# A change to a kernel

A Trainium2 kernel in Tile. Each change is traced through the code before it is run; then its result is given, and at the end why.

## The inputs

From the reference program:

~~~python
D_MODEL = 1024
BATCH = 1
SEQ = 512
DEPTH = 1
GLA_HEADS = 4
GLA_DK = 128
GLA_DV = 128
GLA_RANK = 16
GLA_TAU = 16.0
GLA_CHUNK = 64
CONV_CH = D_MODEL // 2
CONV_K = 3
SWA_Q_HEADS = 8
SWA_KV_HEADS = 2
SWA_HEAD_DIM = 64
SWA_WINDOW = 128
D_FF = 2816
FFN_CONV_K = 3
N_BRANCH = 3
EPS = 1e-6
MIX_SIZES = (
    GLA_HEADS * GLA_DK,
    GLA_HEADS * GLA_DK,
    GLA_HEADS * GLA_DV,
    GLA_HEADS * GLA_DV,
    GLA_RANK,
    CONV_CH,
    CONV_CH,
    CONV_CH,
    SWA_Q_HEADS * SWA_HEAD_DIM,
    SWA_KV_HEADS * SWA_HEAD_DIM,
    SWA_KV_HEADS * SWA_HEAD_DIM,
    N_BRANCH * D_MODEL,
)
D_IN_TOTAL = sum(MIX_SIZES)
kernel_name = 'hybrid_gla_shortconv_swa_sink_block'
_drawn_inputs = setup_inputs
def setup_inputs(seed: int = 0) -> dict:
    key = jax.random.key(seed)
    ks = jax.random.split(key, 17)
    f32 = jnp.float32
    def nrm(k, shape, scale):
        return jax.random.normal(k, shape, f32) * scale
    return {
        'x': nrm(ks[0], (BATCH, SEQ, D_MODEL), 1.0),
        'g_mix': 1.0 + nrm(ks[1], (DEPTH, D_MODEL), 0.02),
        'w_in': nrm(ks[2], (DEPTH, D_MODEL, D_IN_TOTAL), D_MODEL ** -0.5),
        'gla_w_alpha': nrm(ks[3], (DEPTH, GLA_RANK, GLA_HEADS * GLA_DK), GLA_RANK ** -0.5),
        'gla_b_alpha': nrm(ks[4], (DEPTH, GLA_HEADS * GLA_DK), 0.02),
        'gla_norm_g': 1.0 + nrm(ks[5], (DEPTH, GLA_HEADS * GLA_DV), 0.02),
        'conv_w': nrm(ks[6], (DEPTH, CONV_K, CONV_CH), CONV_K ** -0.5),
        'swa_sinks': nrm(ks[7], (DEPTH, SWA_Q_HEADS), 0.5),
        'w_gla_o': nrm(ks[8], (DEPTH, GLA_HEADS * GLA_DV, D_MODEL), (GLA_HEADS * GLA_DV) ** -0.5),
        'w_conv_o': nrm(ks[9], (DEPTH, CONV_CH, D_MODEL), CONV_CH ** -0.5),
        'w_swa_o': nrm(ks[10], (DEPTH, SWA_Q_HEADS * SWA_HEAD_DIM, D_MODEL), (SWA_Q_HEADS * SWA_HEAD_DIM) ** -0.5),
        'w_o': nrm(ks[11], (DEPTH, D_MODEL, D_MODEL), D_MODEL ** -0.5),
        'g_ffn': 1.0 + nrm(ks[12], (DEPTH, D_MODEL), 0.02),
        'w_up': nrm(ks[13], (DEPTH, D_MODEL, 2 * D_FF), D_MODEL ** -0.5),
        'ffn_conv_w': nrm(ks[14], (DEPTH, FFN_CONV_K, 2 * D_FF), FFN_CONV_K ** -0.5),
        'w_down': nrm(ks[15], (DEPTH, D_FF, D_MODEL), D_FF ** -0.5),
        'g_final': 1.0 + nrm(ks[16], (D_MODEL,), 0.02),
    }
def setup_inputs(seed=0):
    import zlib
    import numpy as np
    out = dict(_drawn_inputs(seed))
    spreads = {}
    factors = {'gla_b_alpha': 8.0,
     'gla_norm_g': 8.0,
     'swa_sinks': 34.157,
     'g_ffn': 4.452,
     'g_final': 8.157}
    for name, (base, spread) in spreads.items():
        noise = np.random.default_rng([zlib.crc32(name.encode()), seed]).standard_normal(out[name].shape)
        drawn = base * np.exp(spread * noise) if base else spread * noise
        out[name] = __import__('jax').numpy.asarray(drawn.astype(out[name].dtype))
    for name, factor in factors.items():
        out[name] = (out[name] * factor).astype(out[name].dtype)
    return out
~~~

## The kernel

This version passes the check below.

~~~python
from contextlib import ExitStack
import concourse.bass as bass
import concourse.tile as tile
from concourse import mybir
from concourse._compat import with_exitstack
F32 = mybir.dt.float32
F32R = mybir.dt.float32r
U32 = mybir.dt.uint32
AF = mybir.ActivationFunctionType
ALU = mybir.AluOpType
AX = mybir.AxisListType
P = 128
S = 512
D = 1024
NT = S // P
KT = D // P
GH = 4
SH = 8
DFF = 2816
NFF = DFF // P
EPS = 1e-6
NSLOT = 45
GAP = 5
TAU = 16.0
FGAP = 3
LAG = 5
NCONST = 6 * P
GQ, GK, GV, GR, GA = 0, 512, 1024, 1536, 2048
CX, CB, CC = 2064, 2576, 3088
SQ, SK, GT = 3600, 4112, 4368
@with_exitstack
def trunk(ctx, tc, x, g_mix, w_in, w_alpha, b_alpha, norm_g, conv_w, sinks, w_gla, w_conv, w_swa,
          w_o, g_ffn, w_up, fconv_w, w_down, g_final, consts, out):
    nc = tc.nc
    mm = nc.tensor.matmul
    pc = ctx.enter_context(tc.tile_pool(name="pc", bufs=1))
    pw = ctx.enter_context(tc.tile_pool(name="pw", bufs=2))
    ph = ctx.enter_context(tc.tile_pool(name="ph", bufs=1))
    ps = ctx.enter_context(tc.tile_pool(name="ps", bufs=8, space=bass.MemoryType.PSUM))
    small = ctx.enter_context(tc.tile_pool(name="small", bufs=4))
    def bank():
        return ps.tile([P, 512], F32, tag="b", name="bank")
    class W:
        def __init__(self):
            self.todo, self.raw, self.done, self.pieces = [], [], [], []
            self.after, self.hold = (), False
        def add(self, *loads, n=2048):
            self.todo.append((loads, n))
        def load(self):
            loads, n = self.todo[len(self.raw)]
            raw = pw.tile([P, 2048], F32, tag="raw", name="raw", bufs=3)
            for dst, src in loads:
                nc.sync.dma_start(out=dst(raw), in_=src)
            self.raw.append(raw)
        def prepare(self):
            i = len(self.done)
            n = self.todo[i][1]
            hi = pw.tile([P, 2048], F32R, tag="whi", name="whi")
            lo = pw.tile([P, 2048], F32R, tag="wlo", name="wlo")
            self.done.append((hi, lo))
            for c in range(0, n, 1024):
                self.pieces.append((i, slice(c, min(n, c + 1024))))
        def behind(self):
            stack = ExitStack()
            for ins in self.after:
                stack.enter_context(tc.issue_after(ins.ins))
            return stack
        def piece(self):
            if self.pieces and not self.hold:
                i, c = self.pieces.pop(0)
                (hi, lo), raw = self.done[i], self.raw[i]
                with self.behind():
                    nc.scalar.copy(out=hi[:, c], in_=raw[:, c])
                    nc.vector.tensor_sub(out=lo[:, c], in0=raw[:, c], in1=hi[:, c].bitcast(F32))
        def take(self, i):
            while len(self.raw) < min(i + 3, len(self.todo)):
                self.load()
            while len(self.done) < min(i + 2, len(self.todo)):
                self.prepare()
            while self.pieces and self.pieces[0][0] <= i:
                self.piece()
            return self.done[i]
    w = W()
    at = {}
    side = []
    def tick():
        w.piece()
        for task in list(side):
            if next(task, side) is side:
                side.remove(task)
    def drain():
        while side:
            tick()
    def block(name, *loads, n=2048):
        at[name] = len(w.todo)
        w.add(*loads, n=n)
    def cols(src, c0, c, k0=0, kt=KT):
        k = src[k0 * P:(k0 + kt) * P, c0:c0 + c].rearrange("(k p) c -> p k c", p=P)
        return (lambda raw: raw[:, :kt * c].rearrange("p (k c) -> p k c", c=c)), k
    for i in range(2):
        for nm, c0 in (("gq", GQ), ("gk", GK)):
            block(f"{nm}{i}", *(
                ((lambda raw, j=j: raw[:, 1024 * j:1024 * j + 1024].rearrange("p (k c) -> p k c", c=P)),
                 w_in[:, c0 + j * P:c0 + j * P + P].rearrange("(k p) c -> p k c", p=P)) for j in range(2)
            ) if nm + str(i) == "gq0" else (cols(w_in, c0 + 256 * i, 256),))
    for i in range(2):
        block(f"gv{i}", cols(w_in, GV, 512, 4 * i, 4))
    for i in range(2):
        block(f"sq{i}", cols(w_in, SQ + 256 * i, 256))
    block("skv", cols(w_in, SK, 256))
    for i in range(2):
        for nm, c0 in (("cx", CX), ("cc", CC), ("cb", CB)):
            block(f"{nm}{i}", cols(w_in, c0 + 256 * i, 256))
    for i in range(2):
        block(f"gr{i}", cols(w_in, GR, 512, 4 * i, 4))
    for j in range(4):
        for b in range(3):
            block(f"gt{j}{b}", cols(w_in, GT + b * D + 256 * j, 256))
        block(
            f"ya{j}",
            (lambda raw: raw[:, :1024].rearrange("p (k c) -> p k c", c=256),
             w_gla[:, 256 * j:256 * j + 256].rearrange("(k p) c -> p k c", p=P)),
            (lambda raw: raw[:, 1024:].rearrange("p (k c) -> p k c", c=256),
             w_conv[:, 256 * j:256 * j + 256].rearrange("(k p) c -> p k c", p=P)),
        )
        block(
            f"yb{j}",
            (lambda raw: raw[0:64, :1024].rearrange("p (k c) -> p k c", c=256),
             w_swa[0:256, 256 * j:256 * j + 256].rearrange("(k p) c -> p k c", p=64)),
            (lambda raw: raw[64:128, :1024].rearrange("p (k c) -> p k c", c=256),
             w_swa[256:512, 256 * j:256 * j + 256].rearrange("(k p) c -> p k c", p=64)),
            n=1024,
        )
    for c in range(2):
        for i in range(2):
            block(f"wo{c}{i}", cols(w_o, 512 * c, 512, 4 * i, 4))
    for i in range(NFF // 2):
        block(f"ug{i}", cols(w_up, 256 * i, 256))
        block(f"uu{i}", cols(w_up, DFF + 256 * i, 256))
    DOWN = [(0, 2)] + [(2 + 4 * i, 4) for i in range(5)]
    for c in range(2):
        for i, (k0, kt) in enumerate(DOWN):
            block(f"wd{c}{i}", cols(w_down, 512 * c, 512, k0, kt), n=512 * kt)
    def by_channel(acc, hi, lo, xh, xl, kt=KT, n=slice(0, S)):
        todo = []
        for k in range(kt):
            todo += [(hi(k), xh(k)), (hi(k), xl(k))]
        todo += [(lo(k), xh(k)) for k in range(kt)]
        for i, (a, b) in enumerate(todo):
            mm(acc[:, n], a, b[:, n], start=i == 0, stop=i == len(todo) - 1)
            if i % 12 == 11:
                tick()
    def by_token(acc, xh, xl, hi, lo, kt, start, stop):
        for k in range(kt):
            mm(acc, xh(k), hi(k), start=start and k == 0, stop=False)
            mm(acc, xl(k), hi(k), start=False, stop=False)
        for k in range(kt):
            mm(acc, xh(k), lo(k), start=False, stop=stop and k == kt - 1)
        tick()
    def split(hi, lo, src):
        nc.scalar.copy(out=hi, in_=src)
        nc.vector.tensor_sub(out=lo, in0=src, in1=hi.bitcast(F32))
    def rstd_of(ss, n, tag, log=False):
        shape = list(ss.shape)
        v = small.tile(shape, F32, tag=tag + "v", name="v")
        r = small.tile(shape, F32, tag=tag + "r", name="r")
        t = small.tile(shape, F32, tag=tag + "t", name="t")
        nc.vector.tensor_scalar(out=v, in0=ss, scalar1=1.0 / n, scalar2=EPS, op0=ALU.mult, op1=ALU.add)
        if log:
            nc.scalar.activation(out=t, in_=v, func=AF.Ln)
            nc.scalar.activation(out=r, in_=t, func=AF.Exp, scale=-0.5)
        else:
            nc.scalar.activation(out=t, in_=v, func=AF.Sqrt)
            nc.vector.reciprocal(out=r, in_=t)
        u = small.tile(shape, F32, tag=tag + "u", name="u")
        nc.vector.tensor_mul(out=u, in0=r, in1=r)
        nc.vector.tensor_mul(out=u, in0=u, in1=v)
        nc.vector.tensor_scalar(out=u, in0=u, scalar1=-0.5, scalar2=1.5, op0=ALU.mult, op1=ALU.add)
        nc.vector.tensor_mul(out=r, in0=r, in1=u)
        return r
    def rstd_1(ss, e, n, tag, log=False):
        v = small.tile([P, 1], F32, tag=tag + "v", name="v")
        r = small.tile([P, 1], F32, tag=tag + "r", name="r")
        t = small.tile([P, 1], F32, tag=tag + "t", name="t")
        if log:
            nc.scalar.activation(out=t, in_=ss, func=AF.Ln, scale=1.0 / n, bias=e[0])
            rstd_1.last = nc.scalar.activation(out=r, in_=t, func=AF.Exp, scale=-0.5)
        else:
            nc.scalar.activation(out=t, in_=ss, func=AF.Sqrt, scale=1.0 / n, bias=e[0])
            nc.vector.reciprocal(out=r, in_=t)
        nc.vector.tensor_scalar(out=v, in0=ss, scalar1=-0.5 / n, scalar2=e[1], op0=ALU.mult, op1=ALU.add)
        nc.vector.tensor_scalar(out=v, in0=v, scalar1=r, scalar2=r, op0=ALU.mult, op1=ALU.mult)
        nc.vector.tensor_scalar(out=r, in0=v, scalar1=1.5, scalar2=r, op0=ALU.add, op1=ALU.mult)
        return r
    def rstd_part(ss, n, tag):
        e = small.tile([P, 2], F32, tag=tag + "e", name="e")
        nc.vector.tensor_scalar(out=e[:, 0:1], in0=ss, scalar1=1.0 / n, scalar2=EPS, op0=ALU.mult, op1=ALU.add)
        nc.vector.tensor_scalar_mul(e[:, 1:2], e[:, 0:1], -0.5)
        return e[:, 0:1], e[:, 1:2]
    zero = pc.tile([P, 256], F32, name="zero")
    nc.vector.memset(zero, 0.0)
    idle = bank()
    def warm(n):
        for _ in range(n):
            mm(idle[:, 0:256], zero[:, 0:P], zero, start=True, stop=True)
    warm(6)
    cm_S = ExitStack()
    pS = cm_S.enter_context(tc.tile_pool(name="pS", bufs=NSLOT, side="right"))
    cm_U = ExitStack()
    pU = cm_U.enter_context(tc.tile_pool(name="pU", bufs=1))
    def slot(dt=F32, name="s"):
        return pS.tile([P, 512], dt, tag="s", name=name)
    epsc = pc.tile([P, 2], F32, name="epsc")
    nc.vector.memset(epsc[:, 0:1], EPS)
    nc.vector.memset(epsc[:, 1:2], -0.5 * EPS)
    nc.scalar.preload_act_table_set("natural_log_exp_and_others")
    cst = pc.tile([P, NCONST], F32, name="cst")
    ident, mask, dist, after, after_t, upto_t = (cst[:, i * P:(i + 1) * P] for i in range(6))
    hs = [ph.tile([P, D], F32, name=f"h{t}") for t in range(NT)]
    rows = pc.tile([64, 3, P], F32, name="rows")
    grow = pc.tile([12, P], F32, name="grow")
    def load_x(t):
        nc.sync.dma_start(out=hs[t], in_=x[t * P:(t + 1) * P, :])
    load_x(0)
    load_x(1)
    nc.sync.dma_start(out=cst[:, 0:P], in_=consts[:, 0:P])
    nc.sync.dma_start(out=grow[0:8], in_=g_mix.rearrange("(j p) -> j p", p=P))
    nc.sync.dma_start(out=grow[8:12], in_=b_alpha.rearrange("(j p) -> j p", p=P))
    first, w.todo[0] = w.todo[0], (w.todo[0][0][:1], 2048)
    w.load()
    w.prepare()
    for t in (2, 3):
        load_x(t)
    for dst, src in first[0][1:]:
        nc.sync.dma_start(out=dst(w.raw[0]), in_=src)
    w.load()
    gaw_raw = slot(name="gaw_raw")[:, 0:128].rearrange("p (k c) -> p k c", c=16)
    nc.sync.dma_start(out=gaw_raw, in_=w_in[:, GA:GA + 16].rearrange("(k p) c -> p k c", p=P))
    wa_raw = slot(name="wa_raw")[0:96]
    for i in range(6):
        nc.sync.dma_start(out=wa_raw[16 * i:16 * i + 16], in_=w_alpha)
    nc.sync.dma_start(out=cst[:, P:NCONST], in_=consts[:, P:NCONST])
    w.load()
    nc.sync.dma_start(out=rows[0:44], in_=fconv_w.rearrange("t (j p) -> j t p", p=P))
    nc.sync.dma_start(out=rows[44:48], in_=conv_w.rearrange("t (j p) -> j t p", p=P))
    ng = slot(name="ng")
    nc.sync.dma_start(out=ng, in_=norm_g[None, :].to_broadcast([P, 512]))
    sk = pc.tile([P, SH], F32, name="sk")
    nc.sync.dma_start(out=sk, in_=sinks[None, :].to_broadcast([P, SH]))
    uh = pU.tile([P, KT, S], F32R, name="uh")
    ul = pU.tile([P, KT, S], F32R, name="ul")
    def x_norm(t):
        a = [slot(name="xn") for _ in range(2)]
        sq = pS.tile([P, D], mybir.dt.bfloat16, tag="s", name="sq")
        ss = small.tile([P, 1], F32, tag="xss", name="ss")
        nc.scalar.activation(out=sq, in_=hs[t], func=AF.Square, accum_out=ss)
        r = rstd_1(ss, (epsc[:, 0:1], epsc[:, 1:2]), D, "x", log=True)
        for i in range(2):
            x_norm.last = nc.vector.tensor_scalar_mul(a[i], hs[t][:, 512 * i:512 * i + 512], r)
        return a
    def x_transpose(t, a, tps):
        for k in range(KT):
            c = 256 * (k // 4) + P * (t % 2)
            nc.tensor.transpose(tps[k % 4][:, c:c + P], a[k // 4][:, k % 4 * P:k % 4 * P + P], ident)
    def x_split(two, tps):
        c = slice(256 * two, 256 * two + 256)
        for k in range(KT):
            tp = tps[k % 4][:, k // 4 * 256:k // 4 * 256 + 256]
            hi = nc.scalar.activation(out=uh[:, k, c], in_=tp, func=AF.Copy, scale=gmix[:, k:k + 1])
            lo = nc.vector.scalar_tensor_tensor(out=ul[:, k, c], in0=tp, scalar=gmix[:, k:k + 1],
                                                in1=uh[:, k, c].bitcast(F32), op0=ALU.mult, op1=ALU.subtract)
        return hi, lo
    def uhk(k):
        return uh[:, k, :]
    def ulk(k):
        return ul[:, k, :]
    def a_tile(name, j, n=slice(0, S), acc=None):
        if name == "gq0":
            hi, lo = (a.rearrange("p (j k c) -> p j k c", j=2, c=P)[:, j] for a in w.take(at[name]))
        else:
            hi, lo = (a.rearrange("p (k j c) -> p j k c", j=2, c=P)[:, j] for a in w.take(at[name]))
        acc = acc or bank()
        by_channel(acc, lambda k: hi[:, k], lambda k: lo[:, k], uhk, ulk, n=n)
        return acc
    def b_tiles(name):
        accs = [bank() for _ in range(NT)]
        for i in range(2):
            hi, lo = (a.rearrange("p (k c) -> p k c", c=512) for a in w.take(at[f"{name}{i}"]))
            for t in range(NT):
                tok = slice(t * P, (t + 1) * P)
                by_token(accs[t], lambda k: uh[:, 4 * i + k, tok], lambda k: ul[:, 4 * i + k, tok],
                         lambda k: hi[:, k, :], lambda k: lo[:, k, :], 4, i == 0, i == 1)
                if i:
                    yield t, accs[t]
    qs, ks = [None] * GH, [None] * GH
    def got_q(h, acc):
        qs[h] = slot(name="q")
        nc.scalar.activation(out=qs[h], in_=acc, func=AF.Copy, scale=float(P) ** -0.5)
    def got_k(h, acc):
        ks[h] = slot(name="k")
        nc.vector.tensor_copy(out=ks[h], in_=acc)
    gaws = [slot(F32R, name="gaw").rearrange("p (k c) -> p k c", c=P) for _ in range(2)]
    for gaw in gaws:
        nc.gpsimd.memset(gaw.bitcast(F32), 0.0)
    halves = [slice(0, 256), slice(256, 512)]
    pieces, w.pieces = w.pieces, []
    a0, a1 = x_norm(0), x_norm(1)
    tps = [bank() for _ in range(4)]
    x_transpose(0, a0, tps)
    cwp = bank()
    nc.tensor.transpose(cwp[:, 0:12], grow, ident[0:12, 0:12])
    gmix = pc.tile([P, 12], F32, name="gmix")
    nc.vector.tensor_copy(out=gmix, in_=cwp[:, 0:12])
    ba = gmix[:, 8:12]
    x_transpose(1, a1, tps)
    w.after = x_norm.last, rstd_1.last
    w.pieces = pieces[:1]
    w.piece()
    a2 = x_norm(2)
    w.after = x_split(0, tps)
    a3 = x_norm(3)
    acc0, acc1 = bank(), bank()
    tps = [bank() for _ in range(4)]
    w.hold = True
    a_tile("gq0", 0, halves[0], acc0)
    w.hold = False
    x_transpose(2, a2, tps)
    w.pieces = pieces[1:] + w.pieces
    w.piece()
    x_transpose(3, a3, tps)
    w.after = x_split(1, tps)
    a_tile("gq0", 1, halves[0], acc1)
    a_tile("gq0", 0, halves[1], acc0)
    got_q(0, acc0)
    a_tile("gq0", 1, halves[1], acc1)
    got_q(1, acc1)
    la = [None] * GH
    def log_a():
        wa = slot(F32R, name="wa")[0:96]
        with w.behind():
            for j, gaw in enumerate(gaws):
                raw = gaw_raw[:, 4 * j:4 * j + 4]
                for i in range(3):
                    nc.scalar.copy(out=gaw[:, :, 32 * i:32 * i + 16], in_=raw)
                for i in range(3):
                    nc.vector.tensor_sub(out=gaw[:, :, 32 * i + 16:32 * i + 32], in0=raw,
                                         in1=gaw[:, :, 32 * i:32 * i + 16].bitcast(F32))
            nc.scalar.copy(out=wa, in_=wa_raw)
            nc.vector.tensor_sub(out=wa[64:96], in0=wa_raw[64:96], in1=wa[64:96].bitcast(F32))
        w.after = ()
        yield
        gap = bank()
        for k in range(KT):
            mm(gap, gaws[k // 4][:, k % 4, :], uh[:, k, :], start=k == 0, stop=False)
            mm(gap, gaws[k // 4][:, k % 4, :], ul[:, k, :], start=False, stop=k == KT - 1)
        gl = slot(F32R, name="gl")[0:96]
        nc.scalar.copy(out=gl, in_=gap[0:96])
        nc.vector.tensor_sub(out=gl[32:64], in0=gap[32:64], in1=gl[32:64].bitcast(F32))
        yield
        yield
        for h in range(GH):
            g = bank()
            mm(g, wa[:, h * P:(h + 1) * P], gl, start=True, stop=True)
            e, z = slot(name="e"), slot(name="z")
            nc.scalar.activation(out=e, in_=g, func=AF.Abs, bias=ba[:, h:h + 1])
            nc.vector.tensor_scalar(out=z, in0=g, scalar1=ba[:, h:h + 1], scalar2=0.0, op0=ALU.add, op1=ALU.min)
            nc.scalar.activation(out=e, in_=e, func=AF.Exp, scale=-1.0)
            nc.scalar.activation(out=e, in_=e, func=AF.Ln, bias=1.0)
            yield
            nc.vector.tensor_sub(out=z, in0=z, in1=e)
            la[h] = z
    def running_sums(y, n):
        s = 1
        while s < n:
            g = y.rearrange("p (g s) -> p g s", s=2 * s)
            nc.vector.tensor_add(out=g[:, :, 2 * s - 1], in0=g[:, :, 2 * s - 1], in1=g[:, :, s - 1])
            s *= 2
        s = n // 4
        while s:
            g = y.rearrange("p (n g s) -> p n g s", s=2 * s, g=n // (2 * s))
            nc.vector.tensor_add(out=g[:, :, 1:, s - 1], in0=g[:, :, 1:, s - 1], in1=g[:, :, :-1, 2 * s - 1])
            s //= 2
    ATs, qIs, kTs, decs = [None] * GH, [None] * GH, [None] * GH, [None] * GH
    def factors(h):
        hc = slice(h * P, (h + 1) * P)
        ATs[h] = slot(name="AT")
        nc.gpsimd.memset(ATs[h], 0.0)
        B = la[h]
        running_sums(B, P)
        yield
        B8 = B.rearrange("p (c i) -> p c i", i=64)
        B4 = B.rearrange("p (n i) -> p n i", i=128)
        d1, d2, d3 = slot(name="d1"), slot(name="d2"), slot(name="d3")
        v8 = d1.rearrange("p (c i) -> p c i", i=64)
        d24 = d2.rearrange("p (n i) -> p n i", i=128)
        d34 = d3.rearrange("p (n i) -> p n i", i=128)
        nc.gpsimd.tensor_sub(out=d24, in0=B4, in1=B4[:, :, 127:128].to_broadcast([P, 4, 128]))
        nc.vector.tensor_sub(out=v8, in0=B8, in1=B8[:, :, 31:32].to_broadcast([P, 8, 64]))
        nc.vector.tensor_sub(out=d34, in0=B4, in1=B4[:, :, 63:64].to_broadcast([P, 4, 128]))
        yield
        E2 = slot(name="E2")
        nc.scalar.activation(out=E2, in_=d1, func=AF.Exp, scale=-1 / TAU)
        nc.scalar.activation(out=d1, in_=d1, func=AF.Exp, scale=1 / TAU)
        nc.scalar.activation(out=d34[:, :, 64:128], in_=d34[:, :, 64:128], func=AF.Exp, scale=1 / TAU)
        nc.scalar.activation(out=d34[:, :, 0:64], in_=d34[:, :, 0:64], func=AF.Exp, scale=-1 / TAU)
        yield
        nc.scalar.activation(out=d2, in_=d2, func=AF.Exp, scale=-1 / TAU)
        nc.scalar.activation(out=B, in_=B, func=AF.Exp, scale=1 / TAU)
        while qs[h] is None or ks[h] is None:
            yield
        q4 = qs[h].rearrange("p (n i) -> p n i", i=128)
        k4 = ks[h].rearrange("p (n i) -> p n i", i=128)
        nc.vector.tensor_mul(out=d1, in0=d1, in1=qs[h])
        nc.vector.tensor_mul(out=E2, in0=E2, in1=ks[h])
        nc.vector.tensor_mul(out=d34[:, :, 64:128], in0=d34[:, :, 64:128], in1=q4[:, :, 64:128])
        nc.vector.tensor_mul(out=d34[:, :, 0:64], in0=d34[:, :, 0:64], in1=k4[:, :, 0:64])
        yield
        decs[h] = small.tile([P, 4], F32, tag="dec", name="dec")
        nc.vector.tensor_copy(out=decs[h], in_=B4[:, :, 127])
        nc.gpsimd.tensor_mul(out=d2, in0=d2, in1=ks[h])
        nc.gpsimd.tensor_mul(out=B, in0=B, in1=qs[h])
        qIs[h] = B
        for _ in range(LAG):
            yield
        aps, xps = bank(), bank()
        for n in range(NT):
            c = slice(n * P, (n + 1) * P)
            mm(aps[:, c], E2[:, c], d1[:, c], start=True, stop=True)
        for n in range(NT):
            c = slice(n * P, (n + 1) * P)
            mm(xps[64 * (n % 2):64 * (n % 2) + 64, n // 2 * P:n // 2 * P + P], d3[:, n * P:n * P + 64], d3[:, c],
               start=True, stop=True)
        yield
        AT4 = ATs[h].rearrange("p (n i) -> p n i", i=128)
        nc.vector.copy_predicated(AT4, mask.bitcast(U32)[:, None, :].to_broadcast([P, 4, P]),
                                  aps.rearrange("p (n i) -> p n i", i=128))
        for i in range(2):
            nc.scalar.copy(out=ATs[h][0:64].rearrange("p (m n i) -> p n m i", m=2, n=2)[:, i, :, 64:128],
                           in_=xps[64 * i:64 * i + 64, 0:256].rearrange("p (m i) -> p m i", m=2)[:, :, 64:128])
        kps = bank()
        for n in range(NT - 1):
            c = slice(n * P, (n + 1) * P)
            nc.tensor.transpose(kps[:, c], d2[:, c], ident)
        yield
        kTs[h] = slot(name="kT")
        nc.scalar.copy(out=kTs[h][:, 0:384], in_=kps[:, 0:384])
    def all_factors():
        for h in range(GH):
            while la[h] is None:
                yield
            side.append(factors(h))
            for _ in range(FGAP):
                yield
    side += [log_a(), all_factors()]
    tick()
    for j in range(2):
        got_k(j, a_tile("gk0", j))
    for j in range(2):
        got_q(2 + j, a_tile("gq1", j))
    for j in range(2):
        got_k(2 + j, a_tile("gk1", j))
    cwp = bank()
    for t in range(3):
        nc.tensor.transpose(cwp[:, 64 * t:64 * t + 48], rows[0:48, t, :], ident[0:48, 0:48])
    cw = pc.tile([P, 3, 48], F32, name="cw")
    nc.vector.tensor_copy(out=cw, in_=cwp[:, 0:192].rearrange("p (t j) -> p t j", t=3)[:, :, 0:48])
    vs = []
    for t, acc in b_tiles("gv"):
        v = slot(name="v")
        nc.scalar.copy(out=v, in_=acc)
        vs.append(v)
    Os = [None] * NT
    def normed(n, O):
        sq = slot(name="osq")
        nc.scalar.activation(out=sq, in_=O, func=AF.Square)
        yield
        ss = small.tile([P, GH], F32, tag="oss", name="oss")
        nc.vector.reduce_sum(ss, sq.rearrange("p (h v) -> p h v", h=GH), axis=AX.X)
        r = rstd_of(ss, P, "o", log=True)
        yield
        O4 = O.rearrange("p (h v) -> p h v", h=GH)
        nc.vector.tensor_mul(out=O4, in0=O4, in1=r[:, :, None].to_broadcast([P, GH, P]))
        nc.gpsimd.tensor_mul(out=O, in0=O, in1=ng)
        Os[n] = O
    def states():
        while None in kTs:
            yield
        St = None
        for n in range(NT):
            c = slice(n * P, (n + 1) * P)
            ops = bank()
            for h in range(GH):
                hc = slice(h * P, (h + 1) * P)
                mm(ops[:, hc], ATs[h][:, c], vs[n][:, hc], start=True, stop=n == 0)
                if n:
                    mm(ops[:, hc], qIs[h][:, c], St[:, hc], start=False, stop=True)
            if n < NT - 1:
                sps = bank()
                for h in range(GH):
                    hc = slice(h * P, (h + 1) * P)
                    mm(sps[:, hc], kTs[h][:, c], vs[n][:, hc], start=True, stop=True)
            yield
            if n < NT - 1:
                Sn = slot(name="St")
                if n == 0:
                    nc.vector.tensor_copy(out=Sn, in_=sps)
                else:
                    for h in range(GH):
                        hc = slice(h * P, (h + 1) * P)
                        nc.vector.scalar_tensor_tensor(out=Sn[:, hc], in0=St[:, hc], scalar=decs[h][:, n:n + 1],
                                                       in1=sps[:, hc], op0=ALU.mult, op1=ALU.add)
                St = Sn
            O = slot(name="O")
            nc.scalar.copy(out=O, in_=ops)
            side.append(normed(n, O))
            yield
    side.append(states())
    lower, upper = slice(0, 64), slice(64, 128)
    sqs = []
    for t in range(4):
        acc = a_tile(f"sq{t // 2}", t % 2)
        for a, b in ((lower, upper), (upper, lower)):
            q = slot(F32R, name="sq")
            nc.scalar.activation(out=q[a], in_=acc[a], func=AF.Copy, scale=0.125)
            nc.vector.scalar_tensor_tensor(out=q[b], in0=acc[a], scalar=0.125, in1=q[a].bitcast(F32),
                                           op0=ALU.mult, op1=ALU.subtract)
            sqs.append(q)
    acc = a_tile("skv", 0)
    skh, skl = ([slot(F32R, name=name) for _ in range(2)] for name in ("skh", "skl"))
    for g, a in enumerate((lower, upper)):
        for b in (lower, upper):
            nc.scalar.copy(out=skh[g][b], in_=acc[a])
        for b in (lower, upper):
            nc.vector.tensor_sub(out=skl[g][b], in0=acc[a], in1=skh[g][a].bitcast(F32))
    acc = a_tile("skv", 1)
    svT = slot(name="svT")
    nc.vector.tensor_copy(out=svT, in_=acc)
    bias = [slot(name="bias") for _ in range(2)]
    for h in range(SH):
        nc.gpsimd.tensor_scalar_mul(bias[h // 4][:, h % 4 * P:h % 4 * P + P], dist, 2.0 ** -(h + 1))
    osh = [slot(F32R, name="osh") for _ in range(4)]
    osl = [slot(F32R, name="osl") for _ in range(4)]
    sv = slot(name="sv")
    def values():
        vps = bank()
        for t in range(NT):
            c = slice(t * P, (t + 1) * P)
            nc.tensor.transpose(vps[:, c], svT[:, c], ident)
        yield
        nc.vector.tensor_copy(out=sv, in_=vps)
    none = pc.tile([P, P], F32, name="none")
    nc.gpsimd.memset(none, -1e30)
    def window(n):
        c = slice(n * P, (n + 1) * P)
        kc = slice(n * P - P, n * P + P) if n else slice(0, 256)
        cur = slice(P, 2 * P) if n else slice(0, P)
        mx = small.tile([P, SH], F32, tag="mx", name="mx")
        sb = [None] * SH
        def scores(pr):
            sps = [bank() for _ in range(2)]
            for i in range(2):
                for g in range(2):
                    rg = upper if i else lower
                    q = sqs[4 * g + 2 * pr + i]
                    s_ = sps[i][:, 256 * g:256 * g + 256]
                    mm(s_, q[:, c], skh[g][:, kc], start=True, stop=False)
                    mm(s_, q[rg, c], skl[g][rg, kc], start=False, stop=True)
            return sps
        def biased(pr, sps):
            for i in range(2):
                s = slot(name="sc")[:, 0:256].rearrange("p (g j) -> p g j", g=2)
                ps2 = sps[i].rearrange("p (g j) -> p g j", g=2)
                nc.scalar.copy(out=s, in_=ps2[:, :, cur])
                nc.vector.copy_predicated(s, after.bitcast(U32)[:, None, :].to_broadcast([P, 2, P]),
                                          ps2[:, :, 0:P] if n else none[:, None, :].to_broadcast([P, 2, P]))
                for g in range(2):
                    h = 4 * g + 2 * pr + i
                    nc.vector.tensor_tensor_reduce(out=s[:, g, :], in0=s[:, g, :],
                                                   in1=bias[g][:, h % 4 * P:h % 4 * P + P], scale=1.0, scalar=-3e38,
                                                   op0=ALU.add, op1=ALU.max, accum_out=mx[:, h:h + 1])
                    sb[h] = s[:, g, :]
        s0 = scores(0)
        yield
        s1 = scores(1)
        biased(0, s0)
        yield
        biased(1, s1)
        nm = small.tile([P, SH], F32, tag="nm", name="nm")
        nc.vector.tensor_max(out=mx, in0=mx, in1=sk)
        nc.vector.tensor_scalar_mul(nm, mx, -1.0)
        es = small.tile([P, SH], F32, tag="es", name="es")
        nc.vector.tensor_add(out=es, in0=sk, in1=nm)
        yield
        nc.scalar.activation(out=es, in_=es, func=AF.Exp)
        rs = small.tile([P, SH], F32, tag="rs", name="rs")
        for h in range(SH):
            nc.scalar.activation(out=sb[h], in_=sb[h], func=AF.Exp, bias=nm[:, h:h + 1], accum_out=rs[:, h:h + 1])
        yield
        yield
        nc.vector.tensor_add(out=rs, in0=rs, in1=es)
        nc.vector.reciprocal(out=rs, in_=rs)
        for h in range(SH):
            nc.vector.tensor_scalar_mul(sb[h], sb[h], rs[:, h:h + 1])
        yield
        kts = range(0 if n else 1, 2)
        pts, pps = {}, []
        for g in range(2):
            pps.append(bank())
            for i in range(4):
                nc.tensor.transpose(pps[g][:, i * P:(i + 1) * P], sb[4 * g + i], ident)
        yield
        for kt in kts:
            for g in range(2):
                pts[kt, g] = slot(name="pt")
                nc.vector.tensor_mul(out=pts[kt, g].rearrange("p (i q) -> p i q", i=4),
                                     in0=pps[g].rearrange("p (i q) -> p i q", i=4),
                                     in1=(upto_t if kt else after_t)[:, None, :].to_broadcast([P, 4, P]))
        yield
        ops = bank()
        for kt in kts:
            for g in range(2):
                t = n - 1 + kt
                mm(ops[64 * g:64 * g + 64, :], sv[:, t * P + 64 * g:t * P + 64 * g + 64], pts[kt, g],
                   start=kt == kts[0], stop=kt == 1)
        yield
        for i in range(4):
            split(osh[i][:, c], osl[i][:, c], ops[:, i * P:(i + 1) * P])
    def windows():
        for n in range(NT):
            side.append(window(n))
            for _ in range(GAP):
                yield
    side.append(values())
    side.append(windows())
    def conv3(acc, cwj, name):
        y = slot2(name=name)
        nc.scalar.activation(out=y, in_=acc, func=AF.Copy, scale=cw[:, 2, cwj:cwj + 1])
        nc.vector.scalar_tensor_tensor(out=y[:, 1:], in0=acc[:, :S - 1], scalar=cw[:, 1, cwj:cwj + 1],
                                       in1=y[:, 1:], op0=ALU.mult, op1=ALU.add)
        nc.vector.scalar_tensor_tensor(out=y[:, 2:], in0=acc[:, :S - 2], scalar=cw[:, 0, cwj:cwj + 1],
                                       in1=y[:, 2:], op0=ALU.mult, op1=ALU.add)
        return y
    slot2 = slot
    och, ocl = [], []
    for i in range(2):
        xs_ = []
        for j in range(2):
            acc = a_tile(f"cx{i}", j)
            a = slot(name="cx")
            nc.scalar.copy(out=a, in_=acc)
            xs_.append(a)
        ys = []
        for j in range(2):
            acc = a_tile(f"cc{i}", j)
            nc.vector.tensor_mul(out=xs_[j], in0=acc, in1=xs_[j])
            ys.append(conv3(xs_[j], 44 + 2 * i + j, "cy"))
        for j in range(2):
            acc = a_tile(f"cb{i}", j)
            nc.vector.tensor_mul(out=ys[j], in0=acc, in1=ys[j])
            hi, lo = slot(F32R, name="och"), slot(F32R, name="ocl")
            split(hi, lo, ys[j])
            och.append(hi)
            ocl.append(lo)
    ogh = [slot(F32R, name="ogh") for _ in range(4)]
    ogl = [slot(F32R, name="ogl") for _ in range(4)]
    def gated(t, acc):
        c = slice(t * P, (t + 1) * P)
        s = slot(name="sg")
        nc.scalar.activation(out=s, in_=acc, func=AF.Sigmoid)
        nc.vector.tensor_mul(out=s, in0=acc, in1=s)
        nc.vector.tensor_mul(out=s, in0=s, in1=Os[t])
        yield
        yield
        tp = bank()
        for h in range(GH):
            nc.tensor.transpose(tp[:, h * P:(h + 1) * P], s[:, h * P:(h + 1) * P], ident)
        yield
        for h in range(GH):
            split(ogh[h][:, c], ogl[h][:, c], tp[:, h * P:(h + 1) * P])
    for t, acc in b_tiles("gr"):
        side.append(gated(t, acc))
    mh, ml = [], []
    for j in range(4):
        gts = []
        for b in range(3):
            for i in range(2):
                acc = a_tile(f"gt{j}{b}", i)
                g = slot(name="g")
                nc.scalar.activation(out=g, in_=acc, func=AF.Sigmoid)
                gts.append(g)
        assert not side
        ya = [a.rearrange("p (b k c) -> p b k c", b=2, c=256) for a in w.take(at[f"ya{j}"])]
        for b, (xh, xl) in enumerate(((ogh, ogl), (och, ocl), (osh, osl))):
            if b == 2:
                yb = [a[:, :1024].rearrange("p (k c) -> p k c", c=256) for a in w.take(at[f"yb{j}"])]
            hi, lo = (ya[0][:, b], ya[1][:, b]) if b < 2 else yb
            for i in range(2):
                c = slice(i * P, (i + 1) * P)
                acc = bank()
                by_channel(acc, lambda k: hi[:, k, c], lambda k: lo[:, k, c], lambda k: xh[k], lambda k: xl[k], 4)
                g = gts[2 * b + i]
                nc.vector.tensor_mul(out=g, in0=acc, in1=g)
                m = gts[i]
                if b == 1:
                    nc.gpsimd.tensor_add(out=m, in0=m, in1=g)
                if b == 2:
                    nc.vector.tensor_add(out=m, in0=m, in1=g)
                    hi_, lo_ = slot(F32R, name="mh"), slot(F32R, name="ml")
                    split(hi_, lo_, m)
                    mh.append(hi_)
                    ml.append(lo_)
    cm_U.close()
    pU = cm_U.enter_context(tc.tile_pool(name="pU2", bufs=1))
    uh = pU.tile([P, KT, S], F32R, name="uh2")
    ul = pU.tile([P, KT, S], F32R, name="ul2")
    gf = [slot(name="gf") for _ in range(2)]
    for i in range(2):
        nc.gpsimd.dma_start(out=gf[i], in_=g_ffn[None, 512 * i:512 * i + 512].to_broadcast([P, 512]))
    he = []
    hss = [small.tile([P, 2], F32, tag="hss", name="hss") for _ in range(NT)]
    def add_to_h(t, c, acc, ss, sq):
        cc = slice(512 * c, 512 * c + 512)
        nc.vector.tensor_add(out=hs[t][:, cc], in0=acc, in1=hs[t][:, cc])
        nc.scalar.activation(out=sq, in_=hs[t][:, cc], func=AF.Square, accum_out=ss[:, c:c + 1])
    def h_norm(t):
        r = rstd_1(hss[t][:, 1:2], he[t], D, "h")
        a = [slot(name="hn") for _ in range(2)]
        for i in range(2):
            nc.vector.scalar_tensor_tensor(out=a[i], in0=hs[t][:, 512 * i:512 * i + 512], scalar=r,
                                           in1=gf[i], op0=ALU.mult, op1=ALU.mult)
        return a
    def h_split(t, a):
        for i in range(2):
            tp = bank()
            for k in range(4):
                nc.tensor.transpose(tp[:, k * P:(k + 1) * P], a[i][:, k * P:(k + 1) * P], ident)
            tp4 = tp.rearrange("p (k t) -> p k t", k=4)
            c = slice(t * P, (t + 1) * P)
            split(uh[:, 4 * i:4 * i + 4, c], ul[:, 4 * i:4 * i + 4, c], tp4)
    def wo_part(accs, c, i, t):
        hi, lo = (a.rearrange("p (k c) -> p k c", c=512) for a in w.take(at[f"wo{c}{i}"]))
        tok = slice(t * P, (t + 1) * P)
        by_token(accs[t], lambda k: mh[4 * i + k][:, tok], lambda k: ml[4 * i + k][:, tok],
                 lambda k: hi[:, k, :], lambda k: lo[:, k, :], 4, i == 0, i == 1)
    accs = [bank() for _ in range(NT)]
    for i in range(2):
        for t in range(NT):
            wo_part(accs, 0, i, t)
            if i:
                add_to_h(t, 0, accs[t], hss[t], slot(name="hsq"))
                he.append(rstd_part(hss[t][:, 0:1], D, "h"))
    accs = [bank() for _ in range(NT)]
    hn = []
    for two in range(2):
        for i in range(2):
            for t in (2 * two, 2 * two + 1):
                wo_part(accs, 1, i, t)
                if i:
                    add_to_h(t, 1, accs[t], hss[t], slot(name="hsq"))
                    hn.append(h_norm(t))
                elif two:
                    h_split(t - 2, hn[t - 2])
    first3 = [("ug0", 0), ("ug0", 1), ("uu0", 0)]
    early = []
    for i, (name, j) in enumerate(first3):
        early.append(a_tile(name, j, halves[0]))
        if i:
            h_split(1 + i, hn[1 + i])
    cm_S.close()
    cm_F = ExitStack()
    pF = cm_F.enter_context(tc.tile_pool(name="pF", bufs=1, side="right"))
    def slot2(name="s"):
        return pF.tile([P, 512], F32, tag="t", name=name, bufs=22)
    gf = pF.tile([P, D], F32, name="gf")
    nc.gpsimd.dma_start(out=gf, in_=g_final[None, :].to_broadcast([P, D]))
    def up_tile(name, j):
        if early and (name, j) in first3:
            return a_tile(name, j, halves[1], early.pop(0))
        return a_tile(name, j)
    prods = []
    xs = [None] * len(DOWN)
    def split_prods(i):
        k0, kt = DOWN[i]
        xs[i] = [[], []]
        for k in range(kt):
            for part, name in zip(xs[i], ("xh", "xl")):
                part.append(pF.tile([P, 512], F32R, tag="t", name=name, bufs=22))
            split(xs[i][0][k], xs[i][1][k], prods[k0 + k])
            yield
    for i in range(NFF // 2):
        gs = []
        if i == NFF // 2 - 1:
            side.append(split_prods(0))
        for j in range(2):
            y = conv3(up_tile(f"ug{i}", j), 2 * i + j, "yg")
            nc.scalar.activation(out=y, in_=y, func=AF.Silu)
            gs.append(y)
        for j in range(2):
            y = conv3(up_tile(f"uu{i}", j), NFF + 2 * i + j, "yu")
            p = pF.tile([P, 512], F32, name=f"p{2 * i + j}")
            nc.vector.tensor_mul(out=p, in0=y, in1=gs[j])
            prods.append(p)
    ss2 = [small.tile([P, 2], F32, tag="fss", name="fss") for _ in range(NT)]
    def down_part(accs, c, i, t):
        kt = DOWN[i][1]
        hi, lo = (a[:, :512 * kt].rearrange("p (k c) -> p k c", c=512) for a in w.take(at[f"wd{c}{i}"]))
        tok = slice(t * P, (t + 1) * P)
        by_token(accs[t], lambda k: xs[i][0][k][:, tok], lambda k: xs[i][1][k][:, tok],
                 lambda k: hi[:, k, :], lambda k: lo[:, k, :], kt, i == 0, i == len(DOWN) - 1)
    last = len(DOWN) - 1
    fe = []
    for c in range(2):
        accs = [bank() for _ in range(NT)]
        for i in range(last + 1 if c == 0 else last - 1):
            drain()
            side.append(split_prods((i + 1) % len(DOWN)))
            for t in range(NT):
                down_part(accs, c, i, t)
                if i == last:
                    add_to_h(t, 0, accs[t], ss2[t], slot2(name="fsq"))
                    fe.append(rstd_part(ss2[t][:, 0:1], D, "f"))
                    nc.gpsimd.tensor_mul(out=hs[t][:, 0:512], in0=hs[t][:, 0:512], in1=gf[:, 0:512])
    drain()
    side.append(split_prods(last))
    for two in range(2):
        for i in (last - 1, last):
            for t in (2 * two, 2 * two + 1):
                down_part(accs, 1, i, t)
                if i == last:
                    add_to_h(t, 1, accs[t], ss2[t], slot2(name="fsq"))
                    r = rstd_1(ss2[t][:, 1:2], fe[t], D, "f")
                    nc.scalar.activation(out=hs[t][:, 0:512], in_=hs[t][:, 0:512], func=AF.Copy, scale=r)
                    nc.vector.scalar_tensor_tensor(out=hs[t][:, 512:], in0=hs[t][:, 512:], scalar=r,
                                                   in1=gf[:, 512:], op0=ALU.mult, op1=ALU.mult)
                    nc.sync.dma_start(out=out[t * P:(t + 1) * P, :], in_=hs[t])
            drain()
    cm_F.close()
    cm_U.close()
_INS = ["x", "g_mix", "w_in", "gla_w_alpha", "gla_b_alpha", "gla_norm_g", "conv_w", "swa_sinks", "w_gla_o",
        "w_conv_o", "w_swa_o", "w_o", "g_ffn", "w_up", "ffn_conv_w", "w_down", "g_final"]
def _constants():
    import numpy as np
    i = np.arange(P)
    ident = np.eye(P, dtype=np.float32)
    same = (i[:, None] // 64) == (i[None, :] // 64)
    mask = ((i[:, None] <= i[None, :]) & same).astype(np.float32)
    dist = -((i[:, None] - i[None, :]) % P).astype(np.float32)
    after = (i[None, :] > i[:, None]).astype(np.float32)
    return np.concatenate([ident, mask, dist, after, after.T, 1 - after.T], axis=1).astype(np.float32)
def kernel(**inputs):
    import numpy as np
    import concourse.bacc as bacc
    from concourse.bass_utils import run_bass_kernel_spmd
    nc = bacc.Bacc("TRN2", target_bir_lowering=False, num_devices=1)
    arrays, args = {}, []
    for name in _INS + ["consts"]:
        if name == "consts":
            a = _constants()
        else:
            a = np.ascontiguousarray(inputs[name])
            if name != "g_final":
                a = a[0]
        arrays[f"in_{name}"] = a
        args.append(nc.dram_tensor(f"in_{name}", a.shape, mybir.dt.from_np(a.dtype), kind="ExternalInput").ap())
    out = nc.dram_tensor("out", (S, D), F32, kind="ExternalOutput").ap()
    with tile.TileContext(nc, schedule_with_timeline_sim=True) as tc:
        trunk(tc, *args, out)
    r = run_bass_kernel_spmd(nc, [arrays], core_ids=[0])
    return r.results[0]["out"].reshape(1, S, D)
~~~

## The check

Each version is built for the chip and then run in the instruction-level simulator with its race detector on. The run must end, and the outputs must be finite and agree with the reference within bounds. A version can fail by a data race, a semaphore race, a deadlock, NaN or inf, wrong values, a read of memory that it has not written, or a refusal by the build. The simulator fills memory that was never written with NaN and refuses most reads of bytes that still belong to an earlier tile. Tile gives a tile its slot at its first write; tiles of one tag take their slots in the order in which the code first writes them, while other ready work may be reordered; a deadlock over slots is found when the kernel is built.

## Change 1, to the kernel above

~~~diff
--- before.py
+++ after.py
@@ -221,6 +221,7 @@
     grow = pc.tile([12, P], F32, name="grow")
     def load_x(t):
         nc.sync.dma_start(out=hs[t], in_=x[t * P:(t + 1) * P, :])
+    squares = pw.tile([P, 2 * D], F32, tag="raw", name="squares", bufs=3)
     load_x(0)
     load_x(1)
     nc.sync.dma_start(out=cst[:, 0:P], in_=consts[:, 0:P])
@@ -251,9 +252,8 @@
     ul = pU.tile([P, KT, S], F32R, name="ul")
     def x_norm(t):
         a = [slot(name="xn") for _ in range(2)]
-        sq = pS.tile([P, D], mybir.dt.bfloat16, tag="s", name="sq")
         ss = small.tile([P, 1], F32, tag="xss", name="ss")
-        nc.scalar.activation(out=sq, in_=hs[t], func=AF.Square, accum_out=ss)
+        nc.scalar.activation(out=squares[:, t % 2 * D:t % 2 * D + D], in_=hs[t], func=AF.Square, accum_out=ss)
         r = rstd_1(ss, (epsc[:, 0:1], epsc[:, 1:2]), D, "x", log=True)
         for i in range(2):
             x_norm.last = nc.vector.tensor_scalar_mul(a[i], hs[t][:, 512 * i:512 * i + 512], r)
~~~

### Trace

1. Hunk by hunk.
   - Hunk 1 adds `squares = pw.tile([P, 2 * D], F32, tag="raw", name="squares", bufs=3)`, before `load_x(0)`. It touches pool `pw`, tag `raw`, shape [128, 2048] fp32.
   - Hunk 2 removes the bf16 `sq` tile from `pS` tag `s`. The Square activation now writes `squares[:, t % 2 * D:t % 2 * D + D]`, with `accum_out=ss` unchanged.
   - No PSUM bank or explicit semaphore is touched.

2. Shape and legality. `2 * D` = 2048 columns, 8 KiB per partition, the same as `raw = pw.tile([P, 2048], F32, tag="raw", name="raw", bufs=3)`, so the tag's slots do not grow. For t = 0, 1, 2, 3 the columns are 0:1024, 1024:2048, 0:1024, 1024:2048, all in bounds. `hs[t]` is [128, 1024] fp32, and ScalarE writing fp32 to SBUF is legal. The values in `squares` are never read; only `ss` is used. The overwrite at t = 2 of t = 0's half is write after write on one engine, which Tile tracks. Nothing wrong here.

3. The removed `sq`. It was one allocation of tag `s` per `x_norm`: 1024 bf16 = 2 KiB, equal to a [128, 512] fp32 slot. Dropping four allocations only lessens pressure on the 45 slots, and no later line names `sq` from that function. Closed.

4. Which slot does `squares` get? The `tile()` call is early, but a slot is given at the first write. First writes of tag `raw`, in code order:
   - The first `w.load()`, after `first, w.todo[0] = ...`, writes raw[0] (first half of gq0); the loop `for dst, src in first[0][1:]` later fills its second half.
   - The second `w.load()` writes raw[1] (gk0).
   - The third `w.load()`, after the `cst[:, P:NCONST]` load, writes raw[2] (gq1).
   - Then `a0, a1 = x_norm(0), x_norm(1)` performs the Square with t = 0, the first write of `squares`.

   With `bufs=3`, `squares` is fourth and must wait for one of the three raw tiles to be released. The early `tile()` call does not reserve a slot.

5. Can raw[0] be released before that Square? A release depends on all accessors. `w.prepare()` queued two pieces for raw[0], columns 0:1024 and 1024:2048, and `pieces, w.pieces = w.pieces, []` sets them aside before `x_norm(0)`. The first is issued by `w.pieces = pieces[:1]` and `w.piece()`, after both norms, with `w.after = x_norm.last, rstd_1.last`. In `piece`, `with self.behind():` puts `nc.scalar.copy(out=hi[:, c], in_=raw[:, c])` behind `rstd_1.last`, the Exp of x_norm(1) on ScalarE, and the subtraction behind `x_norm.last` on VectorE.
   That Exp reads `t`, the Ln of `ss`, which is the accumulator output of the t = 1 Square. That Square writes `squares`, so it needs the slot too.

6. Could reordering of ready work move the piece earlier? The edge from `issue_after` forbids it: the copy is not ready until the Exp is issued. The second piece is later still: `w.pieces = pieces[1:] + w.pieces` comes after `w.after = x_split(0, tps)`, whose instructions read transposes of `a0` and `a1`, the products of the two norms. So raw[0]'s release requires x_norm(0) and x_norm(1) to have run.

7. Could raw[1] or raw[2] be freed instead? Their pieces arise only in `take`. `a_tile("gq0", 0, halves[0], acc0)` calls `take(0)`, which prepares raw[1] through `min(i + 2, ...)` = 2; these pieces sit behind raw[0]'s second piece in `w.pieces` and carry `w.after` from an `x_split`. Raw[2] is prepared at `take(1)`, for gk0, later still. Both depend on normalized x.

8. The cycle is therefore: Square(t = 0) waits for a raw slot; the slot waits for a release of raw[0], raw[1] or raw[2]; each release waits for split instructions; each of those waits for x_norm's results; those wait for the Square writes. In the old code the Square wrote `pS`, with 45 slots, so no such edge existed. No other release can break it, since only these four tiles hold or seek the tag at this point: raw[3] is loaded first at `take(1)`.

9. Weighing. Space, bounds and operands are sound. The slot cycle is certain on any schedule, and a deadlock over slots is found when the kernel is built, before any value could be wrong. The forecast is a deadlock at the first `x_norm(0)` write of `squares`.

Verdict before the run: it deadlocks (chance of passing: 3 in 100).

### Result

The version deadlocked.

~~~text
DeadlockException: Deadlock detected!
Tile squares_96 (needed by I-138, InstActivation from kernel.py::256) is waiting for a slot of tag 'raw' of pool 'pw' (bufs=3); all of that tag's slots are held by raw_102, raw_109, raw_121.
If the tiles on a line above must be live at the same time, raise bufs= for their tag or give some of them another tag.
  line 866, in kernel: with tile.TileContext(nc, schedule_with_timeline_sim=True) as tc:
~~~

## Trying a fix

Step 8 found this cycle: I-138 is the t = 0 Square, and `raw_102`, `raw_109`, `raw_121` are step 4's raw[0], raw[1], raw[2]. A repair needs a free third slot; deferring raw[2] to `take(0)`, after all four Squares, keeps `squares` in tag `raw` without more space.

~~~diff
--- before.py
+++ after.py
@@ -242,5 +242,4 @@
         nc.sync.dma_start(out=wa_raw[16 * i:16 * i + 16], in_=w_alpha)
     nc.sync.dma_start(out=cst[:, P:NCONST], in_=consts[:, P:NCONST])
-    w.load()
     nc.sync.dma_start(out=rows[0:44], in_=fconv_w.rearrange("t (j p) -> j t p", p=P))
     nc.sync.dma_start(out=rows[44:48], in_=conv_w.rearrange("t (j p) -> j t p", p=P))
~~~

First writes of the tag become raw[0], raw[1], `squares`, raw[2]. `take(0)` loads raw[2] through `min(i + 3, len(self.todo))`, after `x_norm(3)` in code. The Squares need only `hs`, so `squares` can be released and raw[2] placed. Later loads find raw[0] to raw[2] as before, and no tag grows. The remaining risk is a changed schedule exposing another slot wait; it looks small. Chance of passing: 90 in 100.

The patched version passed the check.

The run confirms that the build finds a slot order and the outputs agree; it says nothing of a chip, where the patched version was not run. It cures the fault and keeps `squares` in tag `raw`. It gives up the early load of `gq1`, which now waits for a slot to be released. "The Squares need only `hs`" is false: the t = 2 Square also follows t = 0's write. "A repair needs a free third slot" is too strict: the message also offers a larger `bufs` or another tag.

## Why change 1 failed

Tile's rule decides: a slot goes out at a tile's first write and returns only after its last accessor. Before the change the tag `raw` held only prefetched blocks, and its fourth load came in `take(1)`, after the code had issued both pieces of raw[0]. A wait there pointed back to earlier work; the `squares` tile made one point forward.

On a chip. The build stops while the instructions are being ordered, so no program exists and nothing reaches a chip.

The trace in hindsight. Steps 4 to 6 decided it: three loads precede the first write of `squares`, and the first piece is ordered behind the second norm, whose Square also writes `squares`. The patched version removes one of those loads and passes, which bears that count out.

Step 7 is loose, though right at the time of issue, in "these pieces sit behind raw[0]'s second piece in `w.pieces`": the pieces of raw[1] enter `w.pieces` during the first `a_tile("gq0", 0, ...)`, before `w.pieces = pieces[1:] + w.pieces` puts block 0's second piece in front. During that call `w.hold = True` keeps them unissued, which the step does not cite.

It also gives only code order for raw[2]: `log_a` has set `w.after = ()` before `gk0` is taken, so no `issue_after` edge holds those pieces. What ties them to normalized x is the wait for a `whi` and a `wlo` slot behind matmuls on `uh`. The conclusion stands.

The trace named no second fault, and the run of the patched version showed none.

To carry over. When a scratch tile is moved onto a tag shared with other tiles, count the first writes ahead of its own against `bufs`, and check whether every holder's last accessor is ordered, by data, by another slot or by `issue_after`, behind the scratch tile's writer; one holder that is not, and whose accessors can all run, frees a slot.
